# A change to a kernel

A Trainium2 kernel in Tile. Each change is traced through the code before it is run; then its result is given, and at the end why.

## The inputs

From the reference program:

~~~python
D_MODEL = 2048
BATCH = 1
SEQ = 256
DEPTH = 1
N_META = 16
BLOCK = 128
PAD = BLOCK - N_META
EPS = 1e-6
MASK_VALUE = -1e30
FOX_HEADS = 8
FOX_HEAD_DIM = D_MODEL // 16
FOX_WIDTH = FOX_HEADS * FOX_HEAD_DIM
GLA_HEADS = 4
GLA_KEY_WIDTH = D_MODEL // 2
GLA_VAL_WIDTH = D_MODEL
GLA_DK = GLA_KEY_WIDTH // GLA_HEADS
GLA_DV = GLA_VAL_WIDTH // GLA_HEADS
GLA_RANK = 16
GLA_TAU = 16.0
GLA_CHUNK = 64
D_FF = 4 * D_MODEL
SPLITS = (FOX_WIDTH, FOX_WIDTH, FOX_WIDTH, FOX_HEADS,
          GLA_KEY_WIDTH, GLA_KEY_WIDTH, GLA_VAL_WIDTH, GLA_VAL_WIDTH, GLA_RANK,
          D_MODEL, D_MODEL)
D_IN_PROJ = 3 * FOX_WIDTH + FOX_HEADS + 2 * GLA_KEY_WIDTH + 2 * GLA_VAL_WIDTH + GLA_RANK + 2 * D_MODEL
kernel_name = "fox_gla_gated_hybrid_block"
_drawn_inputs = setup_inputs
def setup_inputs(seed: int = 0) -> dict:
    key = jax.random.key(seed)
    ks = jax.random.split(key, 16)
    nrm = lambda k, shape, fan_in: jax.random.normal(k, shape, jnp.float32) * (fan_in ** -0.5)
    gain = lambda k, shape: 1.0 + 0.02 * jax.random.normal(k, shape, jnp.float32)
    return {
        "x": jax.random.normal(ks[0], (BATCH, SEQ, D_MODEL), jnp.float32),
        "meta_tokens": jax.random.normal(ks[1], (N_META, D_MODEL), jnp.float32),
        "norm_mix_g": gain(ks[2], (DEPTH, D_MODEL)),
        "w_in": nrm(ks[3], (DEPTH, D_MODEL, D_IN_PROJ), D_MODEL),
        "b_forget": jax.random.uniform(ks[4], (DEPTH, FOX_HEADS), jnp.float32, 1.0, 5.0),
        "w_alpha2": nrm(ks[5], (DEPTH, GLA_RANK, GLA_KEY_WIDTH), GLA_RANK),
        "b_alpha": 0.01 * jax.random.normal(ks[6], (DEPTH, GLA_KEY_WIDTH), jnp.float32),
        "gla_norm_g": gain(ks[7], (DEPTH, GLA_VAL_WIDTH)),
        "w_o_fox": nrm(ks[8], (DEPTH, FOX_WIDTH, D_MODEL), FOX_WIDTH),
        "w_o_gla": nrm(ks[9], (DEPTH, GLA_VAL_WIDTH, D_MODEL), GLA_VAL_WIDTH),
        "w_out": nrm(ks[10], (DEPTH, D_MODEL, D_MODEL), D_MODEL),
        "norm_mlp_g": gain(ks[11], (DEPTH, D_MODEL)),
        "w_ff1": nrm(ks[12], (DEPTH, D_MODEL, D_FF), D_MODEL),
        "w_ff2": nrm(ks[13], (DEPTH, D_FF, D_MODEL), D_FF),
        "final_norm_g": gain(ks[14], (D_MODEL,)),
    }
def setup_inputs(seed=0):
    import zlib
    import numpy as np
    out = dict(_drawn_inputs(seed))
    spreads = {}
    factors = {'norm_mix_g': 3.667,
     'b_alpha': 8.0,
     'gla_norm_g': 8.0,
     'norm_mlp_g': 11.643,
     'final_norm_g': 7.759}
    for name, (base, spread) in spreads.items():
        noise = np.random.default_rng([zlib.crc32(name.encode()), seed]).standard_normal(out[name].shape)
        drawn = base * np.exp(spread * noise) if base else spread * noise
        out[name] = __import__('jax').numpy.asarray(drawn.astype(out[name].dtype))
    for name, factor in factors.items():
        out[name] = (out[name] * factor).astype(out[name].dtype)
    return out
~~~

## The kernel

This version passes the check below. Parts that the changes do not touch are left out, as marked.

~~~python
from contextlib import ExitStack, nullcontext
import concourse.bass as bass
import concourse.tile as tile
from concourse import mybir
from concourse._compat import with_exitstack
F32 = mybir.dt.float32
F32R = mybir.dt.float32r
BF16 = mybir.dt.bfloat16
I32 = mybir.dt.int32
AF = mybir.ActivationFunctionType
ALU = mybir.AluOpType
AX = mybir.AxisListType
PSUM = bass.MemoryType.PSUM
P = 128
D = 2048
KT = D // P
NM = 16
NT = 256
NA = NM + NT
# ... lines 20 to 25 left out
NG = 4
MASKED = -1e30
BIG = 3.0e38
RAW = 5
NL = 4
# ... lines 31 to 36 left out
def stream():
# ... lines 38 to 59 left out
    for g in range(NG):
# ... lines 61 to 64 left out
def trunk(ctx: ExitStack, tc: tile.TileContext, hT, w_small, w_all, consts, w_alpha2, out):
    nc = tc.nc
    serial = [0]
    def nm(s):
        serial[0] += 1
        return f"{s}_{serial[0]}"
    const = ctx.enter_context(tc.tile_pool(name="const", bufs=1))
    keep = ctx.enter_context(tc.tile_pool(name="keep", bufs=1))
    wp = ctx.enter_context(tc.tile_pool(name="wp", bufs=5))
    tmp = ctx.enter_context(tc.tile_pool(name="tmp", bufs=2))
    dram = ctx.enter_context(tc.tile_pool(name="dram", bufs=1, space=bass.MemoryType.DRAM))
    pg = ctx.enter_context(tc.tile_pool(name="pg", bufs=3, space=PSUM))
    px = ctx.enter_context(tc.tile_pool(name="px", bufs=5, space=PSUM))
    cum = ExitStack()
    lin = cum.enter_context(tc.tile_pool(name="lin", bufs=1))
    def bank(pool, s):
        return pool.tile([P, 512], F32, tag="bank", name=nm(s))
    waiting = []
    def later(n, fn):
        waiting.append([n, fn])
    def issued():
        for e in list(waiting):
            e[0] -= 1
            if e[0] <= 0:
                waiting.remove(e)
                e[1]()
    def flush():
        while waiting:
            issued()
    chunk = [0]
    HK = KT // 2
    def pair(meta=False, low=False):
        n = HK * P
        w = wp.tile([P, 2 * n + 64], F32R, tag="w", name=nm("w"))
        a, b = (0, 20) if meta else (56, 56) if low else (24, 24)
        return [w[:, at : at + n].rearrange("p (k m) -> p k m", m=P) for at in (a, n + b)]
    def weight_half(c, i, hi=None, meta=False, low=False):
        raw = wp.tile([P, HK * P], F32, tag="raw", name=nm("raw"), bufs=RAW)
        upper, lo = pair(meta, low)
        if hi is None:
            hi = upper
        def step(k0, n):
            k = slice(k0, k0 + n)
            cols = slice(k0 * P, (k0 + n) * P)
            nc.sync.dma_start(raw[:, cols], w_all[c][:, i * HK * P + cols.start : i * HK * P + cols.stop])
            r = raw.rearrange("p (k m) -> p k m", m=P)[:, k, :]
            copied = nc.scalar.copy(hi[:, k, :], r).ins
            return copied, nc.vector.tensor_tensor(lo[:, k, :], r, hi[:, k, :].bitcast(F32), op=ALU.subtract).ins
        return hi, lo, step
    def next_weights(keep_hi=None, meta=False, low=False):
        c = chunk[0]
        chunk[0] += 1
        parts = []
        for i in range(2):
            hi, lo, step = weight_half(c, i, None if keep_hi is None else keep_hi[:, HK * i : HK * (i + 1), :], meta, low)
            copied = step(0, HK)
            parts.append((hi, lo))
        made(*copied)
        return lambda k: (parts[k // HK][0][:, k % HK, :], parts[k // HK][1][:, k % HK, :])
    behind = []
    def made(copied, cut, units=2):
        for e in list(behind):
            e[0] -= units
            if e[0] <= 0:
# ... lines 129 to 154 stand in the diff
        return x.rearrange("p o t -> p (o t)")
    def mac2(ps, hi, lo, x, first, last):
        nc.tensor.matmul(steps(ps), hi, steps(row(x)), start=first, stop=False)
        nc.tensor.matmul(steps(ps[:, 0:NT]), lo, steps(x[:, 0, :]), start=False, stop=last)
    def mac3(ps, hi, lo, k, first, last):
        if hi is not None:
            nc.tensor.matmul(steps(ps[:, X_LO]), hi, steps(x_lo[:, k]), start=first, stop=False, skip_group_check=True)
        if lo is not None:
            nc.tensor.matmul(steps(ps[:, 0:NA]), lo, steps(x_hi[:, k]), start=False, stop=last and hi is None, skip_group_check=True)
        if hi is not None:
            nc.tensor.matmul(steps(ps[:, 0:NA]), hi, steps(x_hi[:, k]), start=False, stop=last, skip_group_check=True)
    def gemm2(w, x, k0=0, nk=KT, pool=None, last=None):
        ps = bank(pool or pg, "ps")
        for k in range(nk):
            hi, lo = w(k0 + k)
            if last is None or k < nk - 1:
                mac2(ps, hi, lo, x[:, k], k == 0, k == nk - 1)
            else:
                nc.tensor.matmul(steps(ps), hi, steps(row(x[:, k])), start=False, stop=False)
# ... lines 174 to 195 stand in the diff
        n = 4 * NT
        for t, r in enumerate(rows):
            nc.vector.transpose(both[:, 0:n].rearrange("p (i t j r) -> p t i j r", i=4, t=2, r=32)[:, t],
                                r().rearrange("p j (i s) -> p i j s", i=4, s=32))
        there = far or dram.tile([P, n], F32, tag="there", name=nm("there"), bufs=2)
        def away():
            for c in range(4):
                nc.scalar.dma_start(there.rearrange("(i s) (c e) -> c s i e", i=4, c=4)[c],
                                    both[32 * c : 32 * c + 32, 0:n].rearrange("s (i e) -> s i e", i=4))
        behind.append([slots[0], away])
        if reload:
            behind.append([slots[0], reload])
        if far is None:
            back = both[:, n:]
            behind.append([slots[1], lambda: nc.scalar.dma_start(back, there)])
            behind.append([slots[2], lambda: then(returned(back))])
    def returned(back):
        return back.rearrange("p (c t j r) -> p j t c r", c=4, t=2, r=32)
    def turned_parts(dst, b, back):
        for t in range(2):
            hi, lo = (dst[:, 4 * b : 4 * b + 4, o, P * t : P * t + P].rearrange("p j (c r) -> p j c r", r=32)
                      for o in range(2))
            split_to(hi, lo, back[:, :, t])
    def gemm_all(w):
        ps = bank(pg, "psa")
        for k in range(KT):
            hi, lo = w(k)
            mac3(ps, hi, lo, k, k == 0, k == KT - 1)
        join(ps)
        issued()
        return ps
    def join(ps):
        b = tmp.tile([P, NM], F32, tag="join", name=nm("join"))
        nc.scalar.copy(b, ps[:, NA : NA + NM])
        nc.vector.tensor_tensor(ps[:, 0:NM], ps[:, 0:NM], b, op=ALU.add)
    def total(ps, t=None):
        b = tmp.tile([P, NT], F32, tag="evb", name=nm("evb"), bufs=1)
        nc.scalar.copy(b, ps[:, NT:512])
        if t is None:
            t = tmp.tile([P, NT], F32, tag="evt", name=nm("evt"), bufs=4)
        nc.vector.tensor_tensor(t, ps[:, 0:NT], b, op=ALU.add)
        return t
    def split_to(dst_hi, dst_lo, src):
        nc.scalar.copy(dst_hi, src)
        nc.vector.tensor_tensor(dst_lo, src, dst_hi.bitcast(F32), op=ALU.subtract)
    def split(pool, tag, src, bufs=None):
        kw = {} if bufs is None else {"bufs": bufs}
        hi = pool.tile(list(src.shape), F32R, tag=tag + "h", name=nm(tag + "h"), **kw)
        lo = pool.tile(list(src.shape), F32R, tag=tag + "l", name=nm(tag + "l"), **kw)
        split_to(hi, lo, src)
        return hi, lo
    def three(out, lhs, rhs, first, last):
        nc.tensor.matmul(out, lhs[0], rhs[0], start=first, stop=False)
        nc.tensor.matmul(out, lhs[0], rhs[1], start=False, stop=False)
        nc.tensor.matmul(out, lhs[1], rhs[0], start=False, stop=last)
# ... lines 251 to 254 left out
    def halves(n):
        return [scratch[0].tile([P, NA], F32R, tag=t, name=nm(t), bufs=1)[:, 0:n] for t in ("csh", "csl")]
    def root_of_sums(y, ps, part, v, scale):
        hi, lo = halves(y.shape[-1])
        split_to(hi, lo, part)
        nc.tensor.matmul(ps, ones_r[:, 0:P], hi, start=True, stop=False)
        nc.tensor.matmul(ps, ones_r[:, 0:P], lo, start=False, stop=True)
        root(y, ps, v, part, scale)
    def root(y, ps, v, r, scale):
        nc.vector.tensor_scalar(v, ps, scale, EPS, op0=ALU.mult, op1=ALU.add)
        nc.vector.tensor_scalar(r.bitcast(I32), v.bitcast(I32), 1, None, op0=ALU.logical_shift_right)
        nc.vector.tensor_scalar(y.bitcast(I32), r.bitcast(I32), -1.0, 1597463007.0, op0=ALU.mult, op1=ALU.add)
        for _ in range(3):
            nc.vector.tensor_tensor(r, y, y, op=ALU.mult)
            nc.vector.scalar_tensor_tensor(r, r, -0.5, v, op0=ALU.mult, op1=ALU.mult)
            nc.vector.scalar_tensor_tensor(y, r, 1.5, y, op0=ALU.add, op1=ALU.mult)
    def operand(pool, name, nk=KT, at=0, **kw):
        t = pool.tile([P, at + nk * 2 * NT], F32R, name=nm(name), **kw)
        return t[:, at:].rearrange("p (k o t) -> p k o t", o=2, t=NT)
    h = keep.tile([P, KT, NA + 3], F32, tag="h", name="h")
    ROW = 576
    x_row = keep.tile([P, 0 + KT * ROW + 24], F32R, tag="s1", name="x")[:, 0 : 0 + KT * ROW].rearrange(
# ... lines 277 to 279 left out
    X_LO = slice(NM, NM + NA)
# ... lines 281 to 283 left out
    room = keep.tile([P, KT * 2 * NT + 64], F32, tag="s2", name="room")
# ... lines 285 to 300 left out
    warm = bank(px, "warm")
    first_ps = [bank(pg if c < 3 else px, "ps") for c in range(NF)]
    sqs = [take(4, NA) for _ in range(2)]
    acc = take(4, NA)
    meta = take(KT, NM)
    def first_weights(c0, n, k0):
        raw = wp.tile([P, HK * P], F32, tag="raw", name=nm("raw"), bufs=RAW)
        hi, lo = pair()
        r, hi, lo = (t[:, 0 : 2 * n * P].rearrange("p (c k m) -> p c k m", k=2, m=P)
                     for t in (raw, hi.rearrange("p k m -> p (k m)"), lo.rearrange("p k m -> p (k m)")))
        def load(c, m):
            return nc.sync.dma_start(r[:, c : c + m], w_all[c0 + c : c0 + c + m, :, k0 * P : (k0 + 2) * P].rearrange(
                "c p (k m) -> p c k m", m=P))
        def cut(c, m, ks=slice(0, 2)):
            cs = slice(c, c + m)
            i = nc.scalar.copy(hi[:, cs, ks], r[:, cs, ks])
            nc.vector.tensor_tensor(lo[:, cs, ks], r[:, cs, ks], hi[:, cs, ks].bitcast(F32), op=ALU.subtract)
            return i.ins
        return hi, lo, load, cut
    def load_h(eng, k0, n):
        eng.dma_start(h[:, k0 : k0 + n, :], hT[:, k0 : k0 + n, :])
    def square(q):
        sq = acc if q == 0 else sqs[q % 2]
        nc.scalar.activation(sq, h[:, 4 * q : 4 * q + 4, 0:NA], AF.Square)
        if q:
            nc.vector.tensor_tensor(acc, acc, sq, op=ALU.add)
    stages = {}
    def load_stage(s, part):
        c0, n = ((0, 4), (4, 3))[part]
        w = first_weights(c0, n, 2 * s)
        stages.setdefault(s, []).append(w)
# ... lines 332 to 337 left out
    for cols in (NT, NT, NT, NT):
        nc.tensor.matmul(warm[:, 0:cols], ones[:, 0:P], ones[:, 0:cols], start=True, stop=True)
# ... lines 340 to 343 left out
    for s in range(KT // 2):
        if s + 3 < KT // 2:
            with tc.issue_after(load_stage(s + 3, 0).ins):
                load_h(nc.sync, 2 * s + 6, 2)
            last = load_stage(s + 3, 1).ins
        wa, wb = stages[s]
        for kk in range(2):
            k = 2 * s + kk
            nc.scalar.activation(x_hi[:, k], h[:, k, 0:NA], AF.Identity, scale=gain(0, k))
            nc.vector.scalar_tensor_tensor(x_lo[:, k, 0:NT], h[:, k, NM:NA], gain(0, k),
                                           x_hi[:, k, NM:].bitcast(F32), op0=ALU.mult, op1=ALU.subtract)
            xm = meta[:, k, :]
            nc.gpsimd.tensor_tensor(xm, h[:, k, 0:NM], gain(0, k).to_broadcast([P, NM]), op=ALU.mult)
            nc.gpsimd.tensor_tensor(x_lo[:, k, NT:], xm, x_hi[:, k, 0:NM].bitcast(F32), op=ALU.subtract)
            if s == 0:
                wa[3](0, 2, slice(kk, kk + 1))
            elif kk == 0:
                for w, n in ((wa, 4), (wb, 3)):
                    copied = w[3](0, n)
        if s == 0:
            wa[3](2, 2)
            for kk in range(2):
                copied = wb[3](0, 3, slice(kk, kk + 1))
        at = [(w[0][:, c], w[1][:, c]) for w, n in ((wa, 4), (wb, 3)) for c in range(n)]
        def products(c, k, part):
            hi, lo = at[c][0][:, k % 2, :], at[c][1][:, k % 2, :]
            ps, st, sp = first_ps[c], k == 0, k == KT - 1
            if c == NF - 1:
                mac3(ps, hi if part == 0 else None, lo if part else None, k, st, sp and part == 1)
            elif part == 0:
                nc.tensor.matmul(steps(ps), hi, steps(row(x[:, k])), start=st, stop=False)
            else:
                nc.tensor.matmul(steps(ps[:, 0:NT]), lo, steps(x[:, k, 0]), start=False, stop=sp)
        if s < KT // 2 - 1:
            groups = [range(4), range(4, NF)] if s else [range(2), range(2, 4), range(4, NF)]
            order = [(c, 2 * s + kk, part) for g in groups for kk in range(2) for part in range(2) for c in g]
        else:
            order = [(c, 2 * s + kk, part) for c in range(NF) for kk in range(2) for part in range(2)]
        for o in order:
            products(*o)
        if s in (3, 5, 6, 7):
            with tc.issue_after(copied):
                square((3, 5, 6, 7).index(s))
    chunk[0] = NF
    nc.gpsimd.memset(wa2, 0.0)
    with tc.issue_after(last):
# ... lines 390 to 393 left out
    nc.vector.tensor_tensor(acc[:, 0:2, :], acc[:, 0:2, :], acc[:, 2:4, :], op=ALU.add)
    nc.vector.tensor_tensor(acc[:, 0, :], acc[:, 0, :], acc[:, 1, :], op=ALU.add)
    small = []
    for i in range(2):
        w = pair(meta=True)[0]
        nc.gpsimd.memset(w.bitcast(F32), 0.0)
        ws = wsm[:, HK * i : HK * (i + 1), :]
        nc.scalar.copy(w[:, :, 0:40], ws)
        nc.vector.tensor_tensor(w[:, :, 64:104], ws, w[:, :, 0:40].bitcast(F32), op=ALU.subtract)
        small.append(w)
    rb = keep.tile([P, NA], F32, tag="rb", name="rb")
    def norm1():
        root_of_sums(rb, bank(px, "prb")[:, 0:NA], acc[:, 0, :], acc[:, 1, :], 1.0 / D)
    rbt = rb[:, NM:NA]
    ga = lin.tile([P, NA], F32R, name="ga")
    nc.gpsimd.memset(ga.bitcast(F32), 0.0)
    both = take(NA)
    fc = take(NA)[32:40]
    eb_all = lin.tile([P, 8, NT], F32, name="eb_all")
    ends = lin.tile([P, 8, 5], F32, name="ends")
    en_all = lin.tile([P, 8, NA], F32, name="en_all")
    def decays(hd):
        pz = bank(px, "pz"), bank(px, "pz")
        wst = halves(NT)[0]
        nc.scalar.copy(wst, wa2[:, 2 * P * hd : 2 * P * (hd + 1)])
        nc.vector.tensor_tensor(wst[64:80], wa2[64:80, 2 * P * hd : 2 * P * (hd + 1)], wst[64:80].bitcast(F32),
                                op=ALU.subtract)
# ... lines 421 to 440 left out
        nc.vector.tensor_tensor(four, four, half.unsqueeze(3).to_broadcast([P, 2, 4, C]), op=ALU.subtract)
# ... lines 442 to 472 left out
    def padded(pool, name, cols, dtype=F32):
# ... lines 474 to 489 left out
    def gla_head(hd, sg, ready=None):
# ... lines 491 to 547 left out
        def turn(i, vT):
            if not pv:
                pv.extend(bank(px, s) for s in ("p0", "p1"))
            cols = slice(P * i, P * (i + 1))
            nc.tensor.transpose(pv[0][:, cols], vT[:, 0:P], ident)
            nc.tensor.transpose(pv[1][:, cols], vT[:, P : 2 * P], ident)
            if i == 3:
                p2 = bank(px, "p2")[:, 0:P]
                nc.tensor.transpose(p2, vg, ident)
                split_to(*v0, pv[0])
                nc.scalar.copy(v1, pv[1])
                nc.scalar.copy(vz, p2)
# ... lines 560 to 569 left out
        def outputs():
# ... lines 571 to 573 left out
            parts = [(slice(P * n, P * (n + 1)), pos[n // 2][:, NT * (n % 2) : NT * (n % 2 + 1)], n % 2) for n in range(4)]
# ... lines 575 to 609 left out
    att = cum.enter_context(tc.tile_pool(name="att", bufs=1, reuse_waits="tile"))
# ... lines 611 to 615 left out
    ps = bank(pg, "psa")
# ... lines 617 to 645 left out
    late = branches.enter_context(tc.tile_pool(name="late", bufs=1, reuse_waits="tile"))
    of = operand(late, "of", FOX_H, at=24)
    fox = ExitStack()
    att = fox.enter_context(tc.tile_pool(name="fox", bufs=2, reuse_waits="tile"))
# ... lines 650 to 661 left out
    def fox_head(hd):
        fk = att.tile([P, NA], F32, tag="fk", name=nm("fk"))
        fq = att.tile([P, NT], F32, tag="fq", name=nm("fq"))
        ps = gemm_all(next_weights(meta=True))
# ... lines 666 to 694 left out
        ps = gemm_all(next_weights(meta=True))
# ... lines 696 to 713 left out
        def turn_p():
            pt = bank(px, "pt")
# ... lines 716 to 740 left out
        def fill_corners(pu, vz, pz):
            nc.tensor.matmul(pu[:, 2 * P : 3 * P], vz, pz, start=True, stop=True)
            nc.vector.tensor_tensor(og4, og4, pu[:, 2 * P : 3 * P].rearrange("p (h c q) -> p h c q", c=2, q=NM),
                                    op=ALU.add)
            hi, lo = (of[:, hd - 3 : hd + 1, o, :].rearrange("p h (c q) -> p h c q", q=P)[:, :, :, P - NM :]
                      for o in range(2))
            split_to(hi, lo, og4)
# ... lines 748 to 754 left out
    def token_sums(dst, src, temp):
# ... lines 756 to 758 left out
        nc.vector.tensor_tensor(c, src(0, 1), src(1, 1), op=ALU.add)
        nc.vector.tensor_tensor(s3, src(0, 0), src(0, 1), op=ALU.subtract)
        nc.vector.tensor_tensor(d, c, src(0, 0), op=ALU.subtract)
        nc.vector.tensor_tensor(s4, src(1, 0), d, op=ALU.subtract)
        split_to(dst[:, :, :, 0, :], dst[:, :, :, 1, :], v)
    def gate(**kw):
        t = total(gemm2(next_weights(), x, **kw))
        nc.gpsimd.tensor_tensor(t, t, rbt, op=ALU.mult)
        s = late.tile([P, NT], F32, tag="gate", name=nm("gate"), bufs=5)
        nc.scalar.activation(s, t, AF.Sigmoid)
        return s
    x_end = late.tile([P, NT + 64], F32R, name="x_end")[:, 32 : 32 + NT]
    nc.scalar.copy(x_end, x[:, KT - 1, 0, :])
    r1_row = late.tile([P, 6], F32, name="r1")
    r1 = r1_row[:, 0:2]
    line1 = dram.tile([1, NT], F32, name="line1")
# ... lines 775 to 777 left out
    s_x = keep.tile([P, 16 * P + 64], F32R, tag="h", name="s_x")[:, SX_AT : SX_AT + 16 * P].rearrange(
        "p (s k o m) -> p s k o m", k=2, o=2, m=P)
    gains = r1_row[:, 2:6].unsqueeze(2)
    v4, v4s = (wp.tile([P, HK * P], F32, tag="raw", name=nm("raw"), bufs=RAW) for _ in range(2))
# ... lines 782 to 784 left out
    nc.vector.tensor_tensor(v4, v4, gains.to_broadcast([P, 4, NT]), op=ALU.mult)
    v4 = v4.rearrange("p k (t c r) -> p k t c r", t=2, r=32)
    token_sums(s_x, lambda i, t: v4[:, 2 * i : 2 * i + 2, t], v4s)
    ahead = [gate(last=x_end if i == 4 else None) for i in range(5)]
# ... lines 789 to 791 left out
    mp = mix.enter_context(tc.tile_pool(name="mix", bufs=1, reuse_waits="tile"))
    yf = mp.tile([P, 4, NT], F32, name="yf")
    def fetched(c0, k0, hold=None, pairs=False):
        if hold:
            raw = hold_pool[0].tile([P, HK * P], F32, tag=hold, name=nm(hold))
        else:
            raw = wp.tile([P, HK * P], F32, tag="raw", name=nm("raw"), bufs=RAW)
        cols = slice(k0 * P, (k0 + 2) * P)
        if pairs:
            for c in range(2):
                nc.sync.dma_start(raw[:, HK * P // 2 * c : HK * P // 2 * (c + 1)].rearrange("p (h e) -> p h e", h=2),
                                  w_all[c0 + c].rearrange("p (h e) -> p h e", h=2)[:, :, cols])
            return raw
        nc.sync.dma_start(raw.rearrange("p (c k m) -> p c k m", k=2, m=P),
                          w_all[c0 : c0 + 4, :, cols].rearrange("c p (k m) -> p c k m", m=P))
        return raw
    def cut(raw, low=False):
        hi, lo = (t.rearrange("p k m -> p (k m)").rearrange("p (k c m) -> p k c m", k=2, m=P) for t in pair(low=low))
        r = raw.rearrange("p (c k m) -> p k c m", k=2, m=P)
        copied = nc.scalar.copy(hi, r).ins
        made(copied, nc.vector.tensor_tensor(lo, r, hi.bitcast(F32), op=ALU.subtract).ins, 1)
        return [t.rearrange("p k c m -> p k (c m)") for t in (hi, lo)]
    def less(dst, a, b):
        tc.keep_in_program_order(nc.vector.tensor_tensor(dst, a, b, op=ALU.subtract))
    hold_pool = [None]
    def product_into(ps, xs, w, start=False):
        for k in range(2):
            hi, lo = w[0][:, k, :], w[1][:, k, :]
            xh, xl = xs(k, 0), xs(k, 1)
            for i, (l, r) in enumerate(((xh, hi), (xh, lo), (xl, hi))):
                nc.tensor.matmul(steps(ps), l, steps(r), start=start and k == 0 and i == 0, stop=False,
                                 skip_group_check=True)
    def tokens(x, t, k0):
        return lambda k, o: x[:, k0 + k, o, P * t : P * t + P]
    def pair_of(f1, x, sums, evict, even, by_rows=False, low=False):
        f2 = f1 + 4
        pools = dict(x=px, v=px, y=pg, z=pg) if low else dict(x=px, v=px, y=px, z=px) if even else dict(
            x=pg, v=pg, y=pg, z=px)
        banks, got = {}, {}
        def bk(n):
            if n not in banks:
                banks[n] = bank(pools[n], "b" + n)
# ... lines 834 to 836 left out
        def own(t, k0):
            return tokens(x, t, k0)
        def split_of(raw):
            return cut(raw, low)
        def summed(i):
            return lambda k, o: sums[:, i, k, o, :]
        def plain(f, k0):
            w = split_of(fetched((f1, f2)[f], k0))
            for t in (0, 1):
                product("yxzv"[2 * f + t], own(t, k0), w)
        def held():
            got["b"], got["c"] = fetched(f2, 0, "hb"), fetched(f2, 2, "hc")
        def step1():
            r11 = fetched(f1, 0)
            w = split_of(r11)
            got["a"] = hold_pool[0].tile([P, HK * P], F32, tag="ha", name=nm("ha"))
            less(got["a"], got["b"], r11)
            product("x", own(0, 0), w, True)
            nc.scalar.copy(bk("y"), bk("x"))
        def step2():
            w = split_of(got["a"])
            less(got["a"], got["c"], got["a"])
            product("v", summed(0), w, True)
            got["m5"] = hold_pool[0].tile([P, 512], F32, tag="m5", name=nm("m5"))
            nc.scalar.copy(got["m5"], bk("v"))
        def step3():
            w = split_of(got["a"])
            less(got["b"], got["c"], got["b"])
            product("x", summed(1), w)
            nc.vector.tensor_tensor(bk("z"), bk("x"), got["m5"], op=ALU.add)
        def step4():
            product("x", summed(2), split_of(got["b"]))
            nc.vector.tensor_tensor(bk("v"), bk("x"), got["m5"], op=ALU.add)
        def step5():
            product("z", summed(3), split_of(got["c"]))
        def step6():
            r21 = fetched(f1, 2)
            w = split_of(r21)
            less(got["a"], r21, got["a"])
# ... lines 876 to 880 left out
        if by_rows:
            order = [(f, k) for k0 in (4, 8) for f in (0, 1) for k in (k0, k0 + 2)]
# ... lines 883 to 885 left out
        def rest(f, k0):
            plain(f, k0)
            if k0 == KT - 2:
                out(f)
        return [held, step1, step2, step3, step4, step5, step6, step7], [lambda e=e: rest(*e) for e in order]
    A0 = chunk[0]
    def columns():
        hold_pool[0] = mp
        waiting_rows, far, made_s = {}, [], {}
        def lone(b, which, k0):
            key = (which, b)
            if k0 == 0:
                waiting_rows[key] = [bank(pg if which == "gla" else px, which), bank(px, which)]
            src, c0 = (og, A0 + 14 * b) if which == "gla" else (of, A0 + 14 * b + 12)
            w = cut(fetched(c0, k0, pairs=which == "fox"), True)
            for t, ps in enumerate(waiting_rows[key]):
                product_into(ps, tokens(src, t, k0), w, k0 == 0)
            if which == "fox" and k0 == 6:
                joined(b)
        def gated(b, f, pt):
            g = "gf"[f]
            u = made_s[b, g] = mp.tile([P, 2, 512], F32, tag="s" + g, name=nm("s" + g))
            for t, ps in enumerate(pt):
                nc.scalar.activation(u[:, t, :], ps, AF.Sigmoid, scale=r1[:, t : t + 1])
            if g == "g":
                for t, ps in enumerate(waiting_rows["gla", b]):
                    nc.vector.tensor_tensor(u[:, t, :], ps, u[:, t, :], op=ALU.mult)
        def joined(b):
            sf, sg = made_s[b, "f"], made_s[b, "g"]
            for t, ps in enumerate(waiting_rows["fox", b]):
                nc.vector.tensor_tensor(sf[:, t, :], ps, sf[:, t, :], op=ALU.mult)
            for t in range(2):
                nc.vector.tensor_tensor(sf[:, t, :], sf[:, t, :], sg[:, t, :], op=ALU.add)
            far.append(dram.tile([P, 4 * NT], F32, tag="far", name=nm("far"), bufs=3))
            turn([lambda t=t: cells(sf[:, t, :]) for t in range(2)], None, sg.rearrange("p t f -> p (t f)"),
                 far=far[b], slots=(8,))
        made_pairs = [pair_of(A0 + 14 * b + 4, x, s_x, lambda f, pt, b=b: gated(b, f, pt), True, low=True)
# ... lines 923 to 927 left out
            work += [lambda b=b, k=k: lone(b, "fox", k) for k in range(0, KT // 2, 2)]
        at = {}
        for n, i in enumerate((-1, 1, 3, 5, 7, 9, 10, 12)):
            at.setdefault(i, []).append(made_pairs[0][0][n])
        for b in (1, 2):
            for n, i in enumerate((-3, -2, 0, 2, 3, 4, 6, 7)):
                at.setdefault(24 * b + i, []).append(made_pairs[b][0][n])
        for run in at[-1]:
            run()
        for i, run in enumerate(work):
            run()
            for step in at.get(i, []):
                step()
            issued()
        chunk[0] += 42
        backs = [mp.tile([P, 4 * NT], F32, tag=t, name=nm("back")) for t in ("ha", "hb", "hc")]
        for b in (0, 1):
            nc.scalar.dma_start(backs[b], far[b])
        behind.append([11, lambda: nc.scalar.dma_start(backs[2], far[2])])
        return backs
    backs = columns()
    residual[0] = keep.tile([P, KT, NA + 3], F32, tag="h", name="h2")
    def reload_h(k0):
        nc.sync.dma_start(residual[0][:, k0 : k0 + 4, :], hT[:, k0 : k0 + 4, :])
    for j0 in (12, 14):
        gates = ahead[0:4] if j0 == 12 else [ahead[4]] + [gate() for _ in range(3)]
        w = next_weights()
        reload_h(2 * (j0 - 12))
        reload_h(2 * (j0 - 12) + 8)
        for j in range(2):
            t = total(gemm2(w, of, k0=8 * j, nk=8))
            nc.vector.tensor_tensor(gates[2 * j], gates[2 * j], t, op=ALU.mult)
        for j in range(2):
            t = total(gemm2(next_weights(), og))
            nc.vector.tensor_tensor(t, gates[2 * j + 1], t, op=ALU.mult)
            nc.vector.tensor_tensor(yf[:, j0 - 12 + j, :], gates[2 * j], t, op=ALU.add)
    y = operand(keep, "y", at=16, tag="s1")
    for b, back in enumerate(backs):
        turned_parts(y, b, returned(back))
    for j in range(12, KT):
        split_to(y[:, j, 0, :], y[:, j, 1, :], yf[:, j - 12, :])
    mix.close()
    branches.close()
    gat = ctx.enter_context(tc.tile_pool(name="gat", bufs=2, reuse_waits="tile"))
# ... lines 972 to 979 stand in the diff
            nc.scalar.activation(sq, ht[:, j, :], AF.Square)
            nc.gpsimd.tensor_tensor(acc, acc, sq, op=ALU.add)
    def add_residual(j, ps):
        b = tmp.tile([P, NT], F32, tag="evb", name=nm("evb"), bufs=1)
        nc.scalar.copy(b, ps[:, NT:512])
        nc.vector.tensor_tensor(ht[:, j, :], ps[:, 0:NT], ht[:, j, :], op=ALU.add)
        nc.vector.tensor_tensor(ht[:, j, :], ht[:, j, :], b, op=ALU.add)
    fast = ExitStack()
    fp = fast.enter_context(tc.tile_pool(name="fast", bufs=1, reuse_waits="tile"))
    def turn_tile():
        return gat.tile([P, KT * P], F32, tag="o", name=nm("turn"))
    def sums_tile(name):
        t = fp.tile([P, 16 * P + 64], F32R, name=name)
        return t[:, SUMS_AT : SUMS_AT + 16 * P].rearrange("p (s k o m) -> p s k o m", k=2, o=2, m=P)
    s_x2, s_a = sums_tile("s_x2"), sums_tile("s_a")
    gained = turn_tile()
    kept = dram.tile([P, KT * NT], F32, name="kept")
    a_box = {}
    def operand_a(g):
        if g not in a_box:
            a_box[g] = operand(keep, "a", at=48, tag="s1")
# ... lines 1001 to 1011 stand in the diff
    def blocks():
        ff[0] += 8
        return ff[0] - 8
    coming = pairs()
    first_pair = next(coming)
    acc2 = gat.tile([P, NT], F32, tag="acc", name="acc2", bufs=1)
    eps = gat.tile([P, 1], F32, name="eps", bufs=1)
    nc.gpsimd.memset(eps, EPS)
    for j in range(KT):
        add_residual(j, gemm2(next_weights(), y))
# ... lines 1022 to 1028 stand in the diff
            g4 = gained[:, 0 : 4 * NT].rearrange("p (j t c r) -> p j t c r", j=4, t=2, r=32)
            token_sums(s_x2, lambda i, t: g4[:, 2 * i : 2 * i + 2, t], gained[:, 4 * NT :])
        if j == 3:
            tc.keep_in_program_order(nc.scalar.preload_act_table_set("natural_log_exp_and_others"))
            steps_now, rest_now = first_pair[1]()
        if j in (3, 5, 8, 11):
            for step in {3: slice(0, 1), 5: slice(1, 3), 8: slice(3, 5), 11: slice(5, 7)}[j], :
                for run in steps_now[step]:
                    run()
        if j % 4 == 3:
# ... lines 1039 to 1045 stand in the diff
    nc.gpsimd.memset(unit.bitcast(F32), 1.0)
    def norm2():
        hi, lo = parts[:, 0:NT], parts[:, NT:]
        split_to(hi, lo, acc2)
        v = gat.tile([P, 2], F32, name="r2v", bufs=1)
        ps = bank(px, "pn")
        for t in range(2):
            for n, part in enumerate((hi, lo)):
                nc.tensor.matmul(steps(ps[:, NT * t : NT * t + NT]), part[:, P * t : P * t + P], steps(unit[:, 0:NT]),
                                 start=(t == 0 and n == 0), stop=(t == 1 and n == 1), skip_group_check=True)
        nc.vector.tensor_copy(v, ps[:, 0 : 2 * NT : NT])
        nc.scalar.activation(r2, v, AF.Ln, scale=1.0 / D, bias=eps)
        nc.scalar.activation(r2, r2, AF.Exp, scale=-0.5)
        nc.vector.tensor_scalar(v, v, 1.0 / D, EPS, op0=ALU.mult, op1=ALU.add)
        r = gat.tile([P, 2], F32, name="r2r", bufs=1)
# ... lines 1061 to 1077 stand in the diff
            nc.scalar.activation(u[:, t, :], pt[t], AF.Relu, scale=r2[:, t : t + 1])
            nc.scalar.activation(u[:, t, :], u[:, t, :], AF.Square)
            return cells(u[:, t, :])
        def ready(back):
# ... lines 1082 to 1088 stand in the diff
        for r, ps in zip(rs, pt):
            if g == 0:
# ... lines 1091 to 1134 stand in the diff
        "p (n k m) -> p n k m", k=KT, m=P)
    ends = []
    def lower(n):
        j, ps = KT - NL + n, bank(pg if n < 2 else px, "ps")
        w = next_weights(whi[:, n], low=True)
        for k in range(KT):
            nc.tensor.matmul(steps(ps[:, 0:NT]), w(k)[1], steps(a[:, k, 0, :]), start=(k == 0), stop=(k == KT - 1))
        ends.append((j, w, ps))
    def half(t0, between, within=None):
        tok = slice(t0, t0 + P)
        sqs = []
        for n in range(NL):
            if t0 == 0:
                lower(n)
            j, w, ps = ends[n]
            for k in range(KT):
                if within and n == NL - 1 and k == 4:
                    ahead = within()
                elif not (within and n == NL - 1 and k > 4):
                    ahead = None
                with tc.issue_after(ahead) if ahead else nullcontext():
                    nc.tensor.matmul(ps[:, NT:], w(k)[0], a[:, k, :, tok], start=(k == 0), stop=(k == KT - 1))
            between[n]()
            if t0 == 0:
                nc.vector.tensor_tensor(ht[:, j, :], ps[:, 0:NT], ht[:, j, :], op=ALU.add)
            for t in (ps[:, NT : NT + P], ps[:, NT + P :]):
                nc.vector.tensor_tensor(ht[:, j, tok], t, ht[:, j, tok], op=ALU.add)
            sq = tail.tile([P, P], F32, tag="sq", name=nm("sq"), bufs=4)
            nc.scalar.activation(sq, ht[:, j, tok], AF.Square)
            nc.scalar.activation(ht[:, j, tok], ht[:, j, tok], AF.Identity, scale=gain(2, j))
            if n < NL - 2:
                nc.gpsimd.tensor_tensor(acc[:, tok], acc[:, tok], sq, op=ALU.add)
            else:
                sqs.append(sq)
        return sqs
    pn = [bank(px, "pn3") for _ in range(2)]
    box = {}
    def row(i, sqs):
        tok = slice(P * i, P * (i + 1))
        sums = pn[i][:, 0:P]
        parts = [acc[:, tok], *sqs]
        for n, part in enumerate(parts):
            mm = nc.tensor.matmul(sums, ones[:, 0:P], part, start=(n == 0), stop=(n == len(parts) - 1))
        v, y, r = (tail.tile([P, P], F32, tag=t, name=nm(t)) for t in ("fv", "fy", "fr"))
        nc.scalar.activation(y, sums, AF.Ln, scale=1.0 / D, bias=eps)
        nc.scalar.activation(y, y, AF.Exp, scale=-0.5)
        nc.vector.tensor_scalar(v, sums, 1.0 / D, EPS, op0=ALU.mult, op1=ALU.add)
        nc.vector.tensor_tensor(r, y, y, op=ALU.mult)
        nc.vector.scalar_tensor_tensor(r, r, -0.5, v, op0=ALU.mult, op1=ALU.mult)
        def last(out):
            nc.vector.scalar_tensor_tensor(out, r, 1.5, y, op0=ALU.add, op1=ALU.mult)
            return out
        box[i] = last
        return mm.ins
    def finish(i):
        tok = slice(P * i, P * (i + 1))
        r_ps = box[i](pn[i][:, P : 2 * P])
        r_sb = box[i](tail.tile([P, P], F32, tag="r", name=nm("r_half")))
        o = gat.tile([P, KT, P], F32, tag="o", name=nm("o"))
        def scale(eng, j0, n, r):
            js = slice(j0, j0 + n)
            eng.tensor_tensor(o[:, js, :], ht[:, js, tok], r.unsqueeze(1).to_broadcast([P, n, P]), op=ALU.mult)
# ... lines 1197 to 1213 left out
    sqs = half(0, [none] * NL)
    sqs1 = half(P, [lambda: box.update(mm=row(0, sqs))] + [none] * (NL - 1), lambda: (finish(0), box["mm"])[1])
    row(1, sqs1)
    finish(1)
def kernel(**inputs):
# ... lines 1219 to 1231 left out
    blocks = stream()
    w_all = np.empty((len(blocks), P, D), f32)
    for i, (name, c, r) in enumerate(blocks):
        m = mats[name]
        dst = w_all[i].reshape(P, KT, P)
# ... lines 1237 to 1253 left out
    arrays = {
        "hT": np.ascontiguousarray(kxm(np.concatenate([hT, gains], axis=1))),
        "w_small": np.ascontiguousarray(kxm(small)),
        "w_all": w_all,
# ... lines 1258 to 1269 left out
~~~

## The check

Each version is built for the chip and then run in the instruction-level simulator with its race detector on. The run must end, and the outputs must be finite and agree with the reference within bounds. A version can fail by a data race, a semaphore race, a deadlock, NaN or inf, wrong values, a read of memory that it has not written, or a refusal by the build. The simulator fills memory that was never written with NaN and refuses most reads of bytes that still belong to an earlier tile. Tile gives a tile its slot at its first write; tiles of one tag take their slots in the order in which the code first writes them, while other ready work may be reordered; a deadlock over slots is found when the kernel is built.

## Change 1, to the kernel above

~~~diff
--- before.py
+++ after.py
@@ -129,26 +129,6 @@
                 behind.remove(e)
                 with tc.issue_after(copied), tc.issue_after(cut):
                     e[1]()
-    def wide_weights(c0, q, low=False, pairs=False):
-        k0 = 4 * q
-        parts = []
-        for i in range(2):
-            raw = wp.tile([P, HK * P], F32, tag="raw", name=nm("raw"), bufs=RAW)
-            hi, lo = (t.rearrange("p k m -> p (k m)").rearrange("p (k c m) -> p k c m", k=2, m=P) for t in pair(low=low))
-            r = raw.rearrange("p (c k m) -> p c k m", k=2, m=P)
-            cols = slice((k0 + 2 * i) * P, (k0 + 2 * i + 2) * P)
-            if pairs:
-                for c in range(2):
-                    nc.sync.dma_start(raw[:, HK * P // 2 * c : HK * P // 2 * (c + 1)].rearrange("p (h e) -> p h e", h=2),
-                                      w_all[c0 + c].rearrange("p (h e) -> p h e", h=2)[:, :, cols])
-            else:
-                nc.sync.dma_start(r, w_all[c0 : c0 + 4, :, cols].rearrange("c p (k m) -> p c k m", m=P))
-            r = r.rearrange("p c k m -> p k c m")
-            copied = nc.scalar.copy(hi, r).ins
-            less = nc.vector.tensor_tensor(lo, r, hi.bitcast(F32), op=ALU.subtract).ins
-            parts.append([t.rearrange("p k c m -> p k (c m)") for t in (hi, lo)])
-        made(copied, less)
-        return lambda k: tuple(t[:, k % 2, :] for t in parts[k % 4 // 2])
     def steps(ap):
         return ap.rearrange("p (i a e) -> p a i e", a=4, e=4)
     def row(x):
@@ -174,22 +154,6 @@
                 nc.tensor.matmul(steps(ps[:, 0:NT]), lo, steps(last), start=False, stop=True)
         issued()
         return ps
-    def token_rows(x, n, between=None, nk=KT, **kw):
-        pts = [[bank(px, "pt") for _ in range(2)] for _ in range(n)]
-        for i, q in [(i, q) for i in range(n) for q in range(nk // 4 - 1)] + [(i, nk // 4 - 1) for i in range(n)]:
-            w = wide_weights(chunk[0] + 4 * i, q, **kw)
-            for k in range(4 * q, 4 * q + 4):
-                hi, lo = w(k)
-                for t, ps in enumerate(pts[i]):
-                    xh, xl = (x[:, k, o, P * t : P * t + P] for o in range(2))
-                    nc.tensor.matmul(steps(ps), xh, steps(hi), start=(k == 0), stop=False)
-                    nc.tensor.matmul(steps(ps), xh, steps(lo), start=False, stop=False)
-                    nc.tensor.matmul(steps(ps), xl, steps(hi), start=False, stop=(k == nk - 1))
-                if between and k == 9:
-                    between()
-        chunk[0] += 4 * n * nk // KT
-        issued()
-        return pts
     def cells(ap):
         return ap.rearrange("p (j m) -> p j m", m=P)
     def turn(rows, then, both, far=None, slots=(10, 12, 14), reload=None):
@@ -972,8 +936,8 @@
     scratch[0] = gat
     ht = residual[0][:, :, NM:NA]
     x2 = operand(keep, "x2", at=24, tag="s2")
-    def square_sum(j, acc):
-        if j == 0:
+    def square_sum(acc, j, first):
+        if first:
             nc.scalar.activation(acc, ht[:, j, :], AF.Square)
         else:
             sq = gat.tile([P, NT], F32, tag="hsq", name=nm("hsq"))
@@ -1001,11 +965,10 @@
         return a_box[g]
     def pairs():
         for g in range(NG):
+            for p in range(2):
+                yield (g, p), lambda: pair_of(blocks(), x2, s_x2, lambda f, pt, g=g, p=p: hidden(
+                    operand_a(g), 2 * p + f, pt, p + f == 0, (g, p, f) == (NG - 1, 1, 1)), p == 0)
             for p in range(1 if g == NG - 1 else 2):
-                yield (g, p), lambda: pair_of(blocks(), x2, s_x2, lambda f, pt, g=g, p=p: hidden(
-                    operand_a(g), 2 * p + f, pt, (7, 10, 13) if (g, f) == (NG - 1, 1) else (7, 11, 14) if p + f == 0 else (7, 11, 15),
-                    g < NG - 1 and p + f == 0), p == 0)
-            for p in range(0 if g == NG - 1 else 2):
                 yield None, lambda: pair_of(blocks(), operand_a(g), s_a, lambda f, pt, g=g, p=p: gathered(g, 2 * p + f, pt), p == 0, p == 0)
     hold_pool[0] = fp
     ff = [chunk[0] + KT]
@@ -1022,7 +985,7 @@
         nc.scalar.activation(x2[:, j, 0, :], ht[:, j, :], AF.Identity, scale=gain(1, j))
         nc.vector.scalar_tensor_tensor(x2[:, j, 1, :], ht[:, j, :], gain(1, j),
                                        x2[:, j, 0, :].bitcast(F32), op0=ALU.mult, op1=ALU.subtract)
-        square_sum(j, acc2)
+        square_sum(acc2, j, j == 0)
         if j < 4:
             nc.vector.tensor_scalar(gained[:, NT * j : NT * (j + 1)], ht[:, j, :], gain(1, j), None, op0=ALU.mult)
         if j == 3:
@@ -1039,7 +1002,6 @@
             nc.scalar.dma_start(kept[:, NT * (j - 3) : NT * (j + 1)].rearrange("p (j t) -> p j t", t=NT),
                                 ht[:, j - 3 : j + 1, :])
     r2 = gat.tile([P, 2], F32, name="r2", bufs=1)
-    r2b = keep.tile([P, NT], F32, tag="rb", name="r2b")
     ones_tile = turn_tile().bitcast(F32R)
     parts = ones_tile[:, PARTS_AT : PARTS_AT + 2 * NT]
     unit = ones_tile[:, PARTS_AT + 1024 + 16 : PARTS_AT + 1024 + 16 + 2 * NT]
@@ -1061,17 +1023,7 @@
         nc.vector.tensor_tensor(r, r2, r2, op=ALU.mult)
         nc.vector.scalar_tensor_tensor(r, r, -0.5, v, op0=ALU.mult, op1=ALU.mult)
         nc.vector.scalar_tensor_tensor(r2, r, 1.5, r2, op0=ALU.add, op1=ALU.mult)
-    def spread():
-        line = dram.tile([1, NT], F32, name="line")
-        nc.gpsimd.dma_start(line.rearrange("o (t p) -> p (o t)", t=2), r2)
-        nc.gpsimd.dma_start(r2b, line.to_broadcast([P, NT]))
-    def relu2(a, f, ps):
-        t = total(ps)
-        nc.vector.scalar_tensor_tensor(t, t, 0.0, r2b, op0=ALU.max, op1=ALU.mult)
-        s = gat.tile([P, NT], F32, tag="hsq", name=nm("asq"))
-        nc.vector.tensor_tensor(s, t, t, op=ALU.mult)
-        split_to(a[:, f, 0, :], a[:, f, 1, :], s)
-    def hidden(a, b, pt, slots, summed=False):
+    def hidden(a, b, pt, summed, last):
         both = turn_tile()
         u = both[:, 4 * NT :].rearrange("p (t f) -> p t f", t=2)
         def part(t):
@@ -1082,7 +1034,7 @@
             turned_parts(a, b, back)
             if summed:
                 token_sums(s_a, lambda i, t: back[:, 2 * i : 2 * i + 2, t], both[:, 0 : 8 * P])
-        turn([lambda t=t: part(t) for t in range(2)], ready, both, slots=slots)
+        turn([lambda t=t: part(t) for t in range(2)], ready, both, slots=(6, 9, 11) if last else (7, 11, 14 if summed else 15))
     def gathered(g, b, pt):
         js = slice(4 * b, 4 * b + 4)
         rs = [ht[:, js, P * t : P * t + P] for t in range(2)]
@@ -1091,44 +1043,50 @@
                 nc.scalar.copy(r, cells(ps))
             else:
                 nc.vector.tensor_tensor(r, cells(ps), r, op=ALU.add)
-        if g < NG - 2:
+        if g != (NG - 1 if b < 2 else NG - 2):
             return
         def add(back):
             for t in range(2):
                 r = ht[:, js, P * t : P * t + P].rearrange("p j (c r) -> p j c r", r=32)
-                nc.gpsimd.tensor_tensor(r, r, back[:, :, t], op=ALU.add)
+                nc.vector.tensor_tensor(r, r, back[:, :, t], op=ALU.add)
+            if b < 2:
+                for i in range(4):
+                    behind.append([1 + i, lambda j=4 * b + i: normed(j)])
         def reload():
             nc.scalar.dma_start(ht[:, js, :], kept[:, 4 * b * NT : 4 * (b + 1) * NT].rearrange("p (j t) -> p j t", t=NT))
-        turn([lambda r=r: r for r in rs], add, turn_tile(), slots=(8, 11, 14), reload=reload)
+        turn([lambda r=r: r for r in rs], add, turn_tile(), slots=((6, 9, 12), (6, 8, 10), (8, 11, 14), (8, 11, 14))[b], reload=reload)
+    sums_begun = []
     def normed(j):
-        square_sum(j, acc)
+        square_sum(acc, j, not sums_begun)
+        sums_begun.append(j)
         nc.scalar.activation(ht[:, j, :], ht[:, j, :], AF.Identity, scale=gain(2, j))
     acc = gat.tile([P, NT], F32, tag="acc", name="acc3", bufs=1)
-    index = 0
+    index, late = 0, []
     while rest_now:
         key, make = next(coming, (None, None))
         steps_next, rest_next = make() if make else ([], [])
         at = {1: (0, 3, 4, 5, 6, 8, 9, 10), 2: (0, 1, 2, 3, 4, 5, 7, 9)}.get(index % 4, (0, 2, 3, 4, 5, 7, 9, 10))
         if index == 0:
             steps_now[7]()
+        ends = index == 4 * NG - 3
         for i, run in enumerate(rest_now):
             run()
             if index == 0 and i == 2:
                 norm2()
             if i in at and steps_next:
-                steps_next[at.index(i)]()
-        if index == 1:
-            spread()
+                if ends and at.index(i) > 4:
+                    late.append(steps_next[at.index(i)])
+                else:
+                    steps_next[at.index(i)]()
+            elif not steps_next and i in (1, 3, 5):
+                late.pop(0)()
         issued()
         rest_now, index = rest_next, index + 1
     a = operand_a(NG - 1)
     chunk[0] = ff[0]
     fast.close()
     tail = ctx.enter_context(tc.tile_pool(name="tail", bufs=2, reuse_waits="tile"))
-    hidden(a, 2, *token_rows(x2, 1), slots=(5, 8, 10))
-    for f in range(12, KT):
-        relu2(a, f, gemm2(next_weights(low=True), x2))
-    for j in range(KT - NL):
+    for j in range(8, KT - NL):
         add_residual(j, gemm2(next_weights(low=True), a))
         normed(j)
     whi = keep.tile([P, 8 + NL * KT * P + 56], F32R, tag="s2", name="whi_last")[:, 40 : 40 + NL * KT * P].rearrange(
~~~

### Trace

1. The diff, in order.
 - `wide_weights` and `token_rows` are removed: users of `wp` tags "raw" and "w", and of px banks.
 - `square_sum(acc, j, first)` takes an explicit first flag.
 - `pairs()` now yields two FF1 pairs for every g, and two FF2 pairs, or one at g=3.
 - `r2b`, `spread` and `relu2` go (tag "rb", a DRAM line, tag "hsq").
 - `hidden` takes `summed, last`, with slots (6,9,11), (7,11,14) or (7,11,15).
 - `gathered` finishes at g=3 for b<2 and at g=2 otherwise; the add moves to vector; `normed` is queued; slots go by b.
 - `normed` uses `sums_begun`. The loop gains `ends` and `late`. The tail runs only j=8..11.

2. Removed names. `token_rows` was the only caller of `wide_weights`, and its tail call goes too. `spread()` and the `relu2` loop go with `r2b`. Hidden values take their norm from `r2` in `AF.Relu, scale=r2[:, t : t + 1]`, written by `norm2` at index 0, i == 2. No printed reader is left.

3. Do the weight blocks still match `w_all`? Each `blocks()` takes 8. Per g<3: 16 FF1 and 16 FF2. At g=3: 16 FF1, then 8 FF2 for b=0,1. Before the change, g=3 took 8+4+4 FF1, then 16 FF2 in order. Now `chunk[0] = ff[0]` points at FF2 block 8, `range(8, KT - NL)` takes 8..11 and `lower` takes 12..15. The order is unchanged.

4. Late binding: `make()` runs right after `next(coming)`, so `operand_a(g)` and `p` are current; the inner lambda freezes g and p. The first pair is made at j == 3, before any other `next`. Correct.

5. Pair indices are 0..14, with index%4 = 0,1 for FF1 and 2,3 for FF2. `4 * NG - 3` = 13 is FF1 p=1 of g=3, and its next is FF2 p=0 at 14. There `at` = (0,3,4,5,6,8,9,10). Positions above 4 are i = 8, 9, 10, so `late` gets step5, step6, step7. Index 14 has empty `steps_next` and pops at i = 1, 3, 5: three pops for three entries. Earlier indices always have steps, so the `elif` never pops an empty list.

6. Can rest products precede step5..7 in the same banks? By step4 every full-bank overwrite printed is done: `scalar.copy(bk("y"), bk("x"))`, z = x + m5, v = x + m5. step5 only accumulates into z. The product lines of step6 and step7 are left out; the seven-product scheme leaves one accumulation each for x and y. Rest adds with start=False, so the order of additions is free. `out(0)` needs k0 = 14, at i=9 if the left-out order continues by f, after the pop at i=5. Nothing printed overwrites a partial sum.

7. When is `a` (g=3) written relative to its reads? Each `cut` is one unit, and a plain call cuts before its products.
 - b=0: out at index 12, i=5. step4 gives 1, i6 2, i7 with step5 4, i8 5, i9 with step6 7, i10 with step7 9, i11 10; index 13: i0..i3 give 14. `ready` fires in the cut of i=3; step1 follows. s_a is written there too and step2 reads it at i=4.
 - b=1: out at the end of index 12; index 13 reaches 15 at i=10. Its first read (k=4) is index 14, i=0.
 - b=2: out at index 13, i=5. step3 1, i6 2, step4 3, i7..i11 8; index 14: i0 9, i1 10, step5 11, i2 12, i3 13, step6 14, i4 15. k=8 is first read at i=4, after that cut. Exact, and in time.
 - b=3: out at the end of index 13. i0 1, i1 2, step5 3, i2 4, i3 5, step6 6, i4 7, i5 8, step7 9, i6 10, i7 11. k=12 is first read at i=8. In time.
 For g<3, the same count for b=3 gives 9+6 = 15 at i=8, agreeing with the constant 15; this supports one cut per step and the assumed order.

8. Tag "o" has two buffers. Could a third tile be written before the first one's last use? b=0 ends at 13/i3, b=2 starts at 13/i5; b=1 ends at 13/i10, b=3 starts at 13/i11; b=2 ends at 14/i4 and b=3 at 14/i7; the gathered tiles start at 14/i9 and 14/i11. Before them, gathered b=2 (index 11) ends at 12/i2 and b=3 ends at 12/i8, against starts at 12/i5 and 12/i11. No slot cycle.

9. DRAM tag "there" is written with `bufs=2`. In the tail each `next_weights` counts 2. Gathered b=0 has 2 at loop end, b=1 has 0. After j=8: 4/2; j=9: 6/4, b=0 away; j=10: 8/6, b=1 away; j=11: 10/8, both return; lower(0): 12/10, both `add`. At most two are live.

10. `ht` contents. For b<2, g=0 copies, g=1,2,3 add, then turn; away and then `reload` from `kept`, then `add`. The old turn at g=2 is skipped, so rows stay row-shaped for g=3. For b≥2 the turn is at g=2 and completes in index 12, before `add_residual(8)`. The vector add has two SBUF inputs starting at partition 0 and SBUF output: legal, and the mixed-quadrant hazard the Trainium skill gives in "VectorE: DVE Perf Modes" does not arise.

11. Is `acc` begun before it is read? The first `normed` is j=8, with `sums_begun` empty, so Square writes acc. Queued entries 1..4 are appended at lower(0) while a snapshot is iterated, so they start at lower(1): two fire there, the other two at lower(2), for both b. That covers j=0..7 before `row(0, sqs)`, which sits in the second `half`. Each j of 0..11 is summed once, and 12..15 in `half`.

12. Rebound names: `late` was a pool, already closed, and its user `gate` is not called later in print. `ends` becomes a bool and then `ends = []` before `lower`. `last` in `hidden` is a parameter. These close.

13. PSUM. Indices 13 and 14 keep the odd/even alternation: z of 13 plus x, y, v, z of 14 makes five px banks. z is created in step3, so deferral adds no bank. `pn` wrote all 512 columns, and the "PSUM — Partial Sum Buffer" page says bits persist until a first_mm, so copy-seeded y and z still accumulate as at lower g. `a` of g=3 takes slot "s1" at 13/i3, after the last read of `a` of g=2 in index 11; `whi` takes "s2" after x2's last read in index 13.

14. SBUF: no tile is added and only existing tags are used, so space does not grow. `fast.close()` comes after step5 read `s_a` and after the last use of the hold tiles; pending queue entries use only `gat`, `ht` and DRAM.

15. No fault follows from the printed lines. The riskiest access is index 14's read of `a` rows 12..15 against the turned write of b=3, closed by slot 11 firing at i=7 against the read at i=8. The next is rows 8..11, closed exactly in the cut of i=4. The remaining doubt is in the left-out rest order and step7. The forecast is that the version passes.

Verdict before the run: it passes the check (chance of passing: 88 in 100).

### Result

The version passed the check.

## Why change 1 passed

A near version read memory that it had not written, or went out of bounds:

~~~text
RuntimeError: Attempt to read data for sbuf tensor a_1775_12726 (id: 1528) accessed memory that's potentially conflicting with
  - a_1598_11466 (line 236, id: 1373)
~~~

From that version to this one:

~~~diff
--- before.py
+++ after.py
@@ -968,5 +968,5 @@
             for p in range(2):
                 yield (g, p), lambda: pair_of(blocks(), x2, s_x2, lambda f, pt, g=g, p=p: hidden(
-                    operand_a(g), 2 * p + f, pt, p + f == 0), p == 0)
+                    operand_a(g), 2 * p + f, pt, p + f == 0, (g, p, f) == (NG - 1, 1, 1)), p == 0)
             for p in range(1 if g == NG - 1 else 2):
                 yield None, lambda: pair_of(blocks(), operand_a(g), s_a, lambda f, pt, g=g, p=p: gathered(g, 2 * p + f, pt), p == 0, p == 0)
@@ -1024,5 +1024,5 @@
         nc.vector.scalar_tensor_tensor(r, r, -0.5, v, op0=ALU.mult, op1=ALU.mult)
         nc.vector.scalar_tensor_tensor(r2, r, 1.5, r2, op0=ALU.add, op1=ALU.mult)
-    def hidden(a, b, pt, summed):
+    def hidden(a, b, pt, summed, last):
         both = turn_tile()
         u = both[:, 4 * NT :].rearrange("p (t f) -> p t f", t=2)
@@ -1035,5 +1035,5 @@
             if summed:
                 token_sums(s_a, lambda i, t: back[:, 2 * i : 2 * i + 2, t], both[:, 0 : 8 * P])
-        turn([lambda t=t: part(t) for t in range(2)], ready, both, slots=(7, 11, 14 if summed else 15))
+        turn([lambda t=t: part(t) for t in range(2)], ready, both, slots=(6, 9, 11) if last else (7, 11, 14 if summed else 15))
     def gathered(g, b, pt):
         js = slice(4 * b, 4 * b + 4)
@@ -1062,5 +1062,5 @@
         nc.scalar.activation(ht[:, j, :], ht[:, j, :], AF.Identity, scale=gain(2, j))
     acc = gat.tile([P, NT], F32, tag="acc", name="acc3", bufs=1)
-    index = 0
+    index, late = 0, []
     while rest_now:
         key, make = next(coming, (None, None))
@@ -1069,4 +1069,5 @@
         if index == 0:
             steps_now[7]()
+        ends = index == 4 * NG - 3
         for i, run in enumerate(rest_now):
             run()
@@ -1074,5 +1075,10 @@
                 norm2()
             if i in at and steps_next:
-                steps_next[at.index(i)]()
+                if ends and at.index(i) > 4:
+                    late.append(steps_next[at.index(i)])
+                else:
+                    steps_next[at.index(i)]()
+            elif not steps_next and i in (1, 3, 5):
+                late.pop(0)()
         issued()
         rest_now, index = rest_next, index + 1
~~~

The deciding place is index 14, where the FF2 pair reads rows 12..15 of the g=3 `a` (block 2, closed in the cut of i=4 just before its read, has less slack, but both versions make it in time), while block 3 of FF1 leaves its banks only at the end of index 13. Its `ready` call writes those rows, and it fires after a count of `cut` calls. With `slots=(6, 9, 11) if last`, eleven are needed. Index 14 supplies eight from i=0..7, and `late.pop(0)()` at i = 1, 3, 5 supplies step5, step6 and step7. The eleventh falls at i=7, before the likely first read of k=12 at i=8 (that order is left out).

In the near version the slot was 15 and no step was deferred. By the cut of i=8 only nine had been counted, and the pair's twelve runs never reach 15. The read of the new `a` therefore came before its write, in bytes still belonging to the previous `a` of tag "s1", which fits `a_1775_12726` against `a_1598_11466`. The block is likely 3, because block 2 would have fired at i=3, before its read at i=4. Neither half suffices alone: 11 without deferral falls at i=10, and deferral with 15 stays late (both not run). The rule comes from the code: `behind` counts cuts, and a read traced before the write finds the old tile.

On a chip. No chip run of this version is shown, and a pass in the simulator leaves that open.

The trace in hindsight. The forecast was right. Step 7 decided it: block 2 fires at its fifteenth cut at i=4, and block 3 at its eleventh at i=7; both recount correctly. Steps 6 and 7 rest on the left-out `rest` order and step7, and step 7 supported this with the g<3 count, 9 + 6 = 15 at i=8. The pass settles, for the simulator, the doubt about that order and about step7's place after early `rest` products. The counts in steps 8, 9 and 11 also hold. The trace did not state that without the deferred steps the write would be late.

To carry over. When a write is fired by a countdown of later calls and the call sequence is shortened or ends, recount the calls left before the first read for each block, above all for the last block, whose following pair has no further steps to supply counts.
